# A change to a kernel

A Trainium2 kernel in Tile. Each change is traced through the code before it is run; then its result is given, and at the end why.

## The inputs

From the reference program:

~~~python
D_MODEL = 1024
BATCH = 1
SEQ = 1024
DEPTH = 1
DEC_BATCH = 8
DEC_SEQ = 8
PAST_LEN = 8192
PAGE_SIZE = 128
EPS = 1e-6
POOL_WINDOWS = (2, 4, 8, 16)
N_POOL_GROUPS = len(POOL_WINDOWS)
D_POOL = D_MODEL // 2
POOL_GROUP = D_POOL // N_POOL_GROUPS
POOL_BUF = max(POOL_WINDOWS) - 1
SSM_EXPAND = 2
D_INNER = SSM_EXPAND * D_MODEL
HEAD_DIM = 64
N_HEADS = D_INNER // HEAD_DIM
N_BC_GROUPS = 4
HEADS_PER_GROUP = N_HEADS // N_BC_GROUPS
D_STATE = 128
CONV_W = 4
D_XBC = D_INNER + 2 * N_BC_GROUPS * D_STATE
CHUNK = 128
N_BRANCH = 2
SPLITS = (D_POOL, 2 * D_POOL, 2 * D_POOL + D_INNER, 2 * D_POOL + D_INNER + D_XBC,
          2 * D_POOL + D_INNER + D_XBC + N_HEADS)
IN_COLS = 2 * D_POOL + D_INNER + D_XBC + N_HEADS + N_BRANCH * D_MODEL
kernel_name = "pool_ssd_gated_hybrid_step"
_drawn_inputs = setup_inputs
def setup_inputs(seed: int = 0) -> dict:
    key = jax.random.key(seed)
    ks = jax.random.split(key, 24)
    nrm = lambda k, shape, s: jax.random.normal(k, shape, jnp.float32) * s
    dt0 = jnp.exp(jax.random.uniform(ks[13], (DEPTH, N_HEADS), jnp.float32, np.log(1e-3), np.log(1e-1)))
    return {
        "x_prompt": nrm(ks[0], (BATCH, SEQ, D_MODEL), 1.0),
        "x_sample": nrm(ks[1], (DEC_BATCH, DEC_SEQ, D_MODEL), 1.0),
        "state_pool": nrm(ks[2], (DEPTH, DEC_BATCH, POOL_BUF, D_POOL), 1.0),
        "state_conv": nrm(ks[3], (DEPTH, DEC_BATCH, CONV_W - 1, D_XBC), 1.0),
        "state_ssm": nrm(ks[4], (DEPTH, DEC_BATCH, N_HEADS, HEAD_DIM, D_STATE), 0.5),
        "c_prompt": nrm(ks[5], (BATCH, D_MODEL), 1.0),
        "c_sample": nrm(ks[6], (DEC_BATCH, D_MODEL), 1.0),
        "w_ada": nrm(ks[7], (DEPTH, D_MODEL, 3 * D_MODEL), 0.5 * D_MODEL ** -0.5),
        "b_ada": nrm(ks[8], (DEPTH, 3 * D_MODEL), 0.02),
        "norm_g": 1.0 + nrm(ks[9], (DEPTH, D_MODEL), 0.05),
        "w_in": nrm(ks[10], (DEPTH, D_MODEL, IN_COLS), D_MODEL ** -0.5),
        "conv_w": nrm(ks[11], (DEPTH, CONV_W, D_XBC), CONV_W ** -0.5),
        "conv_b": nrm(ks[12], (DEPTH, D_XBC), 0.02),
        "dt_bias": dt0 + jnp.log(-jnp.expm1(-dt0)),
        "a_log": jnp.log(jax.random.uniform(ks[14], (DEPTH, N_HEADS), jnp.float32, 1.0, 16.0)),
        "d_skip": 1.0 + nrm(ks[15], (DEPTH, N_HEADS), 0.1),
        "ssm_norm_g": 1.0 + nrm(ks[16], (DEPTH, D_INNER), 0.05),
        "pool_w": nrm(ks[17], (DEPTH, N_POOL_GROUPS, POOL_GROUP, POOL_GROUP), POOL_GROUP ** -0.5),
        "pool_scale": 1.0 + nrm(ks[18], (DEPTH, D_POOL), 0.1),
        "w_pool_out": nrm(ks[19], (DEPTH, D_POOL, D_MODEL), D_POOL ** -0.5),
        "w_ssm_out": nrm(ks[20], (DEPTH, D_INNER, D_MODEL), D_INNER ** -0.5),
        "w_o": nrm(ks[21], (DEPTH, D_MODEL, D_MODEL), D_MODEL ** -0.5),
        "final_g": 1.0 + nrm(ks[22], (D_MODEL,), 0.05),
    }
def setup_inputs(seed=0):
    import zlib
    import numpy as np
    out = dict(_drawn_inputs(seed))
    spreads = {}
    factors = {'d_skip': 8.0, 'ssm_norm_g': 7.011, 'pool_scale': 5.987}
    for name, (base, spread) in spreads.items():
        noise = np.random.default_rng([zlib.crc32(name.encode()), seed]).standard_normal(out[name].shape)
        drawn = base * np.exp(spread * noise) if base else spread * noise
        out[name] = __import__('jax').numpy.asarray(drawn.astype(out[name].dtype))
    for name, factor in factors.items():
        out[name] = (out[name] * factor).astype(out[name].dtype)
    return out
~~~

## The kernel

This version passes the check below. Parts that the changes do not touch are left out, as marked.

~~~python
from contextlib import ExitStack
import concourse.bass as bass
import concourse.tile as tile
from concourse import mybir
from concourse.masks import make_identity
from concourse._compat import with_exitstack
F32 = mybir.dt.float32
F32R = mybir.dt.float32r
AF = mybir.ActivationFunctionType
ALU = mybir.AluOpType
PSUM = bass.MemoryType.PSUM
DRAM = bass.MemoryType.DRAM
PRI = 0
# ... lines 14 to 26 stand in the diff
KT = D // P
SEQ = 1024
NB = 8
NS = 64
T = SEQ + NS
DI = 2048
NH = 32
NG = 4
DP = 512
# ... lines 36 to 39 left out
C_UP, C_ZP, C_Z, C_X, C_DT, C_G = 0, 512, 1024, 3072, 6144, 6176
XG = (2, 5, 9)
BLK = tuple((a * 128, min(b * 128, 1088) - a * 128) for a, b in zip((0,) + XG, XG))
GB = ((0, 384), (384, 352), (736, 352))
WINS = (2, 4, 8, 16)
HF, SB = T // 2, T // 4
FAR = 1e30
@with_exitstack
def tile_pool_ssd_step(
    ctx: ExitStack, tc: tile.TileContext,
    x_prompt, x_sample, state_pool, state_conv, state_ssm, c_prompt, c_sample,
    w_ada, b_ada, norm_g, w_in, conv_w, conv_b, dt_bias, a_log, d_skip, ssm_norm_g,
    pool_w, pool_scale, w_pool_out, w_ssm_out, w_o, final_g,
    y_prompt, y_sample, new_pool_p, new_conv_p, new_ssm_p, new_pool_s, new_conv_s, new_ssm_s,
):
    nc = tc.nc
    uid = [0]
    def nm(s):
        uid[0] += 1
        return f"{s}_{uid[0]}"
    cp = ctx.enter_context(tc.tile_pool(name="cp", bufs=1))
    wp = ctx.enter_context(tc.tile_pool(name="wp", bufs=3))
    sm = ctx.enter_context(tc.tile_pool(name="sm", bufs=2))
    dr = ctx.enter_context(tc.tile_pool(name="dr", bufs=1, space=DRAM))
    psA = ctx.enter_context(tc.tile_pool(name="psA", bufs=3, space=PSUM))
    psB = ctx.enter_context(tc.tile_pool(name="psB", bufs=5, space=PSUM))
    kept = []
    def open_(name, bufs, side="left"):
        cm = tc.tile_pool(name=name, bufs=bufs, side=side, reuse_waits="tile")
        kept.append(cm)
        return cm.__enter__()
    def close(n=1):
        for _ in range(n):
            kept.pop().__exit__(None, None, None)
    hp = open_("hp", 8)
    hs = open_("hs", 3)
    pa = open_("pa", 1)
    right = tc.tile_pool(name="tf", bufs=1, side="right", reuse_waits="tile")
    tfp = right.__enter__()
    def G(shape=(P, T), dt=F32):
        return hp.tile(list(shape), dt, tag="G", name=nm("G"), bufs=8)
    def R(shape=(P, T), dt=F32):
        return hs.tile(list(shape), dt, tag="R", name=nm("R"), bufs=3)
    def Y4(pool, dt=F32R):
        return pool.tile([P, 4, T], dt, tag="Y", name=nm("Y"), bufs=2)
    def PB():
        return psB.tile([P, 512], F32, tag="ps", name=nm("ps"))
    def PA():
        return psA.tile([P, 512], F32, tag="mm", name=nm("mm"))
    def const(shape, name, dt=F32):
        return cp.tile(shape, dt, tag=name, name=name)
    load = nc.sync.dma_start
    store_ = nc.scalar.dma_start
    mm = nc.tensor.matmul
    act = nc.scalar.activation
    V = nc.vector
    ident = const([P, P], "ident")
    make_identity(nc, ident)
    blk = const([NS, NB], "blk")
    nc.gpsimd.memset(blk, 1.0)
    nc.gpsimd.affine_select(blk, blk, [[-8, NB]], ALU.is_ge, 0.0, base=0, channel_multiplier=1)
    nc.gpsimd.affine_select(blk, blk, [[8, NB]], ALU.is_ge, 0.0, base=7, channel_multiplier=-1)
    ones = const([P, P], "ones")
    nc.gpsimd.memset(ones, 1.0)
    eps = const([P, 1], "eps")
    nc.gpsimd.memset(eps, EPS)
# ... lines 106 to 108 left out
    c9 = R([NB + 1, D])
    store_(c9[0:1, :], c_prompt)
    store_(c9[1:NB + 1, :], c_sample)
    vb = sm.tile([44, P], F32, tag="stc", name="vb", bufs=4)
    store_(vb[0:16, :], b_ada[0, 0:2048].rearrange("(m p) -> m p", p=P))
    store_(vb[16:24, :], norm_g[0].rearrange("(m p) -> m p", p=P))
    store_(vb[24:40, :], ssm_norm_g[0].rearrange("(m p) -> m p", p=P))
    store_(vb[40:44, :], pool_scale[0].rearrange("(m p) -> m p", p=P))
    act(c9, c9, AF.Silu)
    scT = const([P, KT, 32], "scT")
    nc.gpsimd.memset(scT, 0.0)
    ps = PB()
    for k in range(KT):
        nc.tensor.transpose(ps[:, k * 9:k * 9 + 9], c9[:, k * P:(k + 1) * P], ident[:9, :9])
    V.tensor_copy(scT[:, :, 0:9], ps[:, :72].rearrange("p (k b) -> p k b", b=9))
    vT = const([P, 44], "vT")
    ps = PB()
    nc.tensor.transpose(ps[:, :44], vb, ident[:44, :44])
    V.tensor_copy(vT, ps[:, :44])
    V.tensor_scalar(vT[:, 8:16], vT[:, 8:16], 1.0, None, ALU.add)
    pscl = vT[:, 40:44]
    def split(raw, kept=None, ncols=P):
        hi = wp.tile([P, 4, P], F32R, tag="whi", name=nm("whi"), bufs=4)
        lo = wp.tile([P, 4, P], F32R, tag="wlo", name=nm("wlo"), bufs=4)
        ins = act(hi[:, :, :ncols], raw[:, :, :ncols], AF.Copy)
        if kept is not None:
            kept.append(ins.ins)
        nc.gpsimd.tensor_tensor(lo[:, :, :ncols], raw[:, :, :ncols], hi[:, :, :ncols].bitcast(F32), ALU.subtract)
        return hi, lo
    def raw_(shape=(P, 4, P)):
        return pa.tile(list(shape), F32, tag="raw", name=nm("raw"), bufs=RAW)
    def prep(src, nk):
        out = []
        with tc.high_priority(PRI):
            for k0 in range(0, nk, 4):
                raw = raw_()
                load(raw, src[k0 * P:(k0 + 4) * P, :].rearrange("(k p) c -> p k c", p=P))
                out.append(split(raw))
        return out
    def wcols(c0):
        return lambda: prep(w_in[0, :, c0:c0 + P], KT)
    xr = []
    xbig = [Y4(hs, F32), Y4(hs, F32)]
    ss = const([P, 9], "ss")
    rs = const([P, 9], "rs")
    hh_ = [None] * KT
    hl_ = [None] * KT
    def x_load(i):
        n = P if i < 8 else NS
# ... lines 158 to 278 stand in the diff
    def gemm_(w, rh, rl, nk, done, blocks=GB):
        for o, n in blocks:
            ps = PA()
            for k in range(nk):
                hi, lo = w[k // 4]
                a, b = hi[:, k % 4, :], lo[:, k % 4, :]
                mm(ps[:, :n], a, rh[k][:, o:o + n], start=(k == 0), stop=False)
                mm(ps[:, :n], a, rl[k][:, o:o + n], start=False, stop=False)
                mm(ps[:, :n], b, rh[k][:, o:o + n], start=False, stop=(k == nk - 1))
            with tc.high_priority(PRI):
                done(o, n, ps)
            yield
    dtb = const([P, 2], "dtb")
    Dv = const([P, 16], "Dv")
    cvT = pa.tile([P, 120], F32, tag="cvT", name="cvT")
    def late_loads():
        va = sm.tile([120, P], F32, tag="stc", name="va", bufs=4)
        load(va[0:96, :], conv_w[0].rearrange("k (m p) -> (k m) p", p=P))
        load(va[96:120, :], conv_b[0].rearrange("(m p) -> m p", p=P))
        V.memset(dtb, 0.0)
# ... lines 299 to 304 stand in the diff
        nc.tensor.transpose(ps[:, :120], va, ident[:120, :120])
        nc.tensor.transpose(ps[:, 120:136], dx.rearrange("m h r -> m (h r)"), ident[:16, :16])
        V.tensor_copy(cvT, ps[:, :120])
        V.tensor_copy(Dv, ps[:, 120:136])
    def dram(name, shape, dt=F32):
        return dr.tile(list(shape), dt, tag=name, name=name)
    acs_d, E_d, dts_d = dram("acs_d", [9, NH, P]), dram("E_d", [NH, NS]), dram("dts_d", [P, T])
    yp_d = dram("yp", [P, 4, T])
    gs_d = [dram(f"gs{m}", [P, T]) for m in range(8)]
    gp_d = [dram(f"gp{m}", [P, T]) for m in range(8)]
    m1_d = [dram(f"m1{m}", [P, T]) for m in range(8)]
    z_d = [dram(f"z{g}", [P, 4, T]) for g in range(NG)]
    xbc_d = [dram(f"xbc{g}", [P, 6, T]) for g in range(NG)]
    ys_d = [dram(f"ys{g}", [P, 4, NS]) for g in range(NG)]
    wp_d = [dram(f"wp{m}", [P, 2, 4, P]) for m in range(8)]
    ws_d = [[dram(f"ws{g}{m}", [P, 2, 4, P]) for m in range(8)] for g in range(NG)]
    def behind(engine):
        return tc.issue_after(next(i for i in reversed(nc.cur_bb.bb.instructions) if i.engine == engine))
    def splits():
        jobs = [(w_pool_out[0, :, m * P:(m + 1) * P], None, wp_d[m]) for m in range(8)]
        jobs += [(w_ssm_out[0, g * 512:(g + 1) * 512, m * P:(m + 1) * P], 24 + 4 * g, ws_d[g][m])
                 for g in range(NG) for m in range(8)]
        raws, made = {}, [0]
        def paced():
            return highs[min(made[0] + 3, len(highs) - 1)]
        def begin(n):
            raws[n] = gas[0].tile([P, 4, P], F32, tag="pw", name=nm("pw"), bufs=2)
            with tc.issue_after(paced()):
                store_(raws[n], jobs[n][0].rearrange("(k p) c -> p k c", p=P))
        def halve(n):
            raw, gain = raws[n], jobs[n][1]
            hi = gas[0].tile([P, 4, P], F32R, tag="ph", name=nm("ph"), bufs=1)
            with tc.issue_after(paced()):
                if gain is not None:
                    for k in range(4):
                        act(raw[:, k], raw[:, k], AF.Copy, scale=vT[:, gain + k:gain + k + 1])
                act(hi, raw, AF.Copy)
                store_(jobs[n][2][:, 0], hi.bitcast(F32))
            nc.gpsimd.tensor_tensor(raw.bitcast(F32R), raw, hi.bitcast(F32), ALU.subtract)
        def end(n):
            with behind(mybir.EngineType.SP):
                load(jobs[n][2][:, 1], raws.pop(n))
        at = {}
        for n in range(len(jobs)):
            for f, step in ((end, 5), (begin, 0), (halve, 3)):
                at.setdefault(n * 18 // 5 + step, []).append((f, n))
        for t in range(max(at) + 1):
            made[0] += 1
            for f, n in sorted(at.get(t, ()), key=lambda x: x[1]):
# ... lines 354 to 357 left out
    def ready(d):
        def ws():
            with tc.high_priority(PRI):
                hi, lo = wtiles()
                load(hi.bitcast(F32), d[:, 0])
                load(lo.bitcast(F32), d[:, 1])
            return [(hi, lo)]
        return ws
# ... lines 366 to 371 left out
    def combine():
# ... lines 373 to 377 left out
        def part(lst, k, src, gps=False):
# ... lines 379 to 400 left out
    def pair_w(c0, c1, pri):
        def run():
            with tc.high_priority(pri):
                raws = []
                for j in range(2):
                    r = pa.tile([P, 4, 2, P], F32, tag="rawA", name=nm("rawA"), bufs=3)
# ... lines 407 to 442 left out
    def product(w, A, use):
        for s in range(2):
            turn[0] ^= 1
            p = (PA if turn[0] else PB)()[:, :SB]
            for k in range(4):
                hi, lo = w[0][:, k], w[1][:, k]
# ... lines 449 to 454 left out
    def strassen(w, d0, d1):
        def tmp(tag):
            return pa.tile([P, 2, SB], F32, tag=tag, name=nm(tag))
        def add(x, y):
            return lambda s, p: V.tensor_tensor(y[:, s], x[:, s], p, ALU.add)
        def out(d, o, x, buf, op=ALU.add):
# ... lines 461 to 483 left out
    def pair(c0, c1, f0, f1, pri=PRI):
        def run(w):
            w, prep = w
# ... lines 487 to 519 left out
    def to_dram(func, dst):
        yield
        def done(o, n, comb, buf):
            s = (o % HF) // SB
            comb(buf[:, s])
            act(buf[:, s], buf[:, s], func)
            if s:
                store_(dst[:, o + n - HF:o + n], buf.rearrange("p s n -> p (s n)"))
        yield done
    def dt_w():
        raw = pa.tile([P, KT, NH], F32, tag="rawA", name="dtw", bufs=3)
        load(raw, w_in[0, :, C_DT:C_DT + NH].rearrange("(k p) c -> p k c", p=P))
        return raw
    def dt_unit(w):
# ... lines 534 to 551 left out
    def u_unit(gi):
# ... lines 553 to 559 left out
        us = small([P, NB, 23], "us", 1)
        def done(o, n, comb, buf):
            e = min(o + n, SEQ) - o
            comb(up[:, 15 + o:15 + o + e], 0, e)
            if e < n:
                comb(us[:, :, 15:23], e, n, lambda t: t.rearrange("p (b t) -> p b t", t=8))
        yield done
        V.memset(up[:, 0:15], 0.0)
        ps = PB()
        nc.tensor.transpose(ps[:, :120], stp, ident[:120, :120])
        V.tensor_copy(us[:, :, 0:15], ps[:, :120].rearrange("p (b t) -> p b t", t=15))
        u64 = sm.tile([P, NB, 8], F32, tag="rsm", name=nm("u64"))
        act(u64, us[:, :, 15:23], AF.Copy)
        u15 = sm.tile([P, 27], F32, tag="t27", name=nm("u15"))
        act(u15[:, 0:15], up[:, SEQ:SEQ + 15], AF.Copy)
        yield
        a, av = up, us
        ab = [GA([P, T]) for _ in range(2)]
        for l in range(L):
# ... lines 579 to 581 left out
            bv = small([P, NB, 23], "bv", 2)
# ... lines 583 to 588 left out
        V.scalar_tensor_tensor(d[:, :SEQ], a[:, 15:15 + SEQ], 1.0 / wn, up[:, 15:15 + SEQ], ALU.mult, ALU.subtract)
        e = sm.tile([P, 15], F32, tag="edge", name=nm("edge"), bufs=1)
        V.tensor_tensor(e[:, :wn - 1], a[:, 15:15 + wn - 1], rc[:, :wn - 1], ALU.mult)
        V.tensor_tensor(d[:, :wn - 1], e[:, :wn - 1], up[:, 15:15 + wn - 1], ALU.subtract)
        V.scalar_tensor_tensor(d[:, SEQ:].rearrange("p (b t) -> p b t", t=8), av[:, :, 15:], 1.0 / wn,
                               us[:, :, 15:], ALU.mult, ALU.subtract)
        yield 1
        ps = PB()
# ... lines 597 to 599 left out
        act(o15, ps[:15, :P], AF.Copy)
        act(o64, ps[:NS, P:2 * P], AF.Copy)
        store_(new_pool_p[0, 0, :, gi * P:(gi + 1) * P], o15)
        store_(new_pool_s[0, :, 7:15, gi * P:(gi + 1) * P], o64)
        y = up[:, :T]
        for o, n in BLK:
            ps = PB()
            mm(ps[:, :n], pwt, d[:, o:o + n], start=True, stop=True)
            act(y[:, o:o + n], ps[:, :n], AF.Copy, scale=pscl[:, gi:gi + 1])
        yp_[gi] = y
        yield 1
    def zp_unit(gi):
        yield
        sz = GA([P, T])
        def done(o, n, comb, buf):
            comb(sz[:, o:o + n])
            act(sz[:, o:o + n], sz[:, o:o + n], AF.Silu)
        yield done
        yield
# ... lines 619 to 638 stand in the diff
        yield
        rp = GA([P, CW_])
        seg = rp[:, SEQ + 3:CW_].rearrange("p (b t) -> p b t", t=11)
        V.memset(rp[:, 0:3], 0.0)
        ps = PB()
        nc.tensor.transpose(ps[:, :24], stc, ident[:24, :24])
        act(seg[:, :, 0:3], ps[:, :24].rearrange("p (b t) -> p b t", t=3), AF.Copy)
        def done(o, n, comb, buf):
            e = min(o + n, SEQ) - o
            comb(rp[:, 3 + o:3 + o + e], 0, e)
            if e < n:
                comb(seg[:, :, 3:11], e, n, lambda t: t.rearrange("p (b t) -> p b t", t=8))
        yield done
        t27 = sm.tile([P, 27], F32, tag="t27", name=nm("t27"))
        act(t27[:, 0:24].rearrange("p (s t) -> p s t", t=3),
            rp[:, SEQ:SEQ + 88].rearrange("p (s t) -> p s t", t=11)[:, :, 0:3], AF.Copy)
        act(t27[:, 24:27], rp[:, SEQ + 88:SEQ + 91], AF.Copy)
        n = CW_ - 3
        d = GA([P, CW_])
        act(d[:, :n], rp[:, 0:n], AF.Identity, scale=cvT[:, mc:mc + 1], bias=cvT[:, 96 + mc:97 + mc])
        yield
        for k in range(1, 4):
            V.scalar_tensor_tensor(d[:, :n], rp[:, k:k + n], cvT[:, 24 * k + mc:24 * k + mc + 1], d[:, :n],
                                   ALU.mult, ALU.add)
            if k < 3:
                yield 1
        s64 = sm.tile([P, NB, 8], F32, tag="rsm", name=nm("s64"))
        act(d[:, :SEQ], d[:, :SEQ], AF.Silu)
        act(s64, d[:, SEQ + 3:CW_].rearrange("p (b t) -> p b t", t=11)[:, :, 0:8], AF.Silu)
        store_(dst[:, :SEQ], d[:, :SEQ])
        store_(dst[:, SEQ:], s64.rearrange("p b t -> p (b t)"))
        ps = PB()
        nc.tensor.transpose(ps[:27, :P], t27, ident)
        o27 = sm.tile([27, P], F32, tag="o27", name=nm("o27"))
        act(o27, ps[:27, :P], AF.Copy)
        store_(new_conv_p[0, 0, :, mc * P:(mc + 1) * P], o27[0:3])
        store_(new_conv_s[0, :, :, mc * P:(mc + 1) * P], o27[3:27])
        yield 1
    gate_d = dram("gate_d", [NB + 1, D])
    sel9 = const([P, NB + 1], "sel9")
# ... lines 679 to 681 left out
    def gate_unit(half):
        c = slice(2 * D + half * 512, 2 * D + half * 512 + 512)
        def ws():
            out = []
            for j in range(4):
                w = GA([P, 2, 512])
                load(w, w_ada[0, 2 * j * P:(2 * j + 2) * P, c].rearrange("(k p) c -> p k c", p=P))
                out.append(w)
            return out
        def run(w):
            bg = GA([P, 512])[:NB + 1]
            load(bg, b_ada[0, c].partition_broadcast(NB + 1))
            pg = PB()
            for kk in range(2):
                for r in range(4):
                    k = 4 * kk + r
                    mm(pg[32 * r:32 * r + 32, :], scT[:, k, :], w[k // 2][:, k % 2], start=(kk == 0), stop=(kk == 1))
            gs = pa.tile([P, 512], F32, tag="c2", name=nm("gs"))
# ... lines 700 to 781 left out
        ps = PB()
# ... lines 783 to 830 left out
    def spt(shape, tag, bufs, dt=F32):
        return sp.tile(list(shape), dt, tag=tag, name=nm(tag), bufs=bufs)
    def ssd_samples(g):
# ... lines 834 to 851 left out
        px = PB()
# ... lines 853 to 868 left out
        for hf in range(2):
# ... lines 870 to 872 left out
            px = PB()
# ... lines 874 to 961 left out
    def ckt(shape, tag, bufs=2):
# ... lines 963 to 982 left out
    def chunk(g, c):
# ... lines 984 to 998 left out
        px = PB()
        for q in range(4):
            nc.tensor.transpose(px[:, q * P:(q + 1) * P], xb[:, q], ident)
        pbc = PB()
        nc.tensor.transpose(pbc[:, :P], Bf, ident)
        mm(pbc[:, P:2 * P], Bf, Cf, start=True, stop=True)
        if c > 0:
            act(pbc[:, 2 * P:3 * P], Cf, AF.Copy)
        pxv = px.rearrange("p (h d) -> p h d", d=64)
        heads = slice(8 * g, 8 * g + 8)
        xd = ckt([P, 8, 64], "xd", 2)
        V.tensor_tensor(xd, pxv, dtT[:, c, heads].unsqueeze(2).to_broadcast([P, 8, 64]), ALU.mult)
        xw = ckt([P, 8, 64], "xw", 1)
        V.tensor_tensor(xw, pxv, wdT[:, c, heads].unsqueeze(2).to_broadcast([P, 8, 64]), ALU.mult)
        V.tensor_tensor(dec, dec, pbc[:, P:2 * P].unsqueeze(1).to_broadcast([P, 8, P]), ALU.mult)
        if c > 0:
            V.tensor_tensor(cE, cE, pbc[:, 2 * P:3 * P].unsqueeze(1).to_broadcast([P, 8, P]), ALU.mult)
        bt = ckt([P, P], "bt", 2)
        act(bt, pbc[:, :P], AF.Copy)
        xD = ckt([P, 4, P], "xD")
        for q in range(4):
            act(xD[:, q], xb[:, q], AF.Copy, scale=Dv[:, 4 * g + q:4 * g + q + 1])
        yield
        if c == 0:
            yh[g], yl[g] = [Y4(hs if g % 2 else hp) for _ in range(2)]
        pu = PB()
        mm(pu, bt, xw.rearrange("p h d -> p (h d)"), start=True, stop=True)
        pi = inner(xd, dec, P, *((hst[g], cE) if c > 0 else ()))
        hn = ckt([P, 512], "hst", 2)
        if c == 0:
            act(hn, pu, AF.Copy)
        else:
            nc.gpsimd.tensor_tensor(hn.rearrange("p (h d) -> p h d", d=64), hst[g].rearrange("p (h d) -> p h d", d=64),
                                    Elb[:, c, heads].unsqueeze(2).to_broadcast([P, 8, 64]), ALU.mult)
# ... lines 1033 to 1037 left out
        if c == NC - 1:
            pt = PB()
# ... lines 1040 to 1042 left out
            act(fo, pt.rearrange("p (q n) -> p q n", n=P), AF.Copy)
            store_(new_ssm_p[0, 0, 8 * g:8 * g + 8].rearrange("(q h) p n -> (h p) q n", h=2), fo)
    def p_split():
        ph, pl = Y4(hs), Y4(hs)
        ph_.extend(ph[:, gi] for gi in range(4))
        pl_.extend(pl[:, gi] for gi in range(4))
        for gi in range(4):
            load(pl[:, gi].bitcast(F32), yp_d[:, gi])
        yield
        for gi in range(4):
            act(ph[:, gi], pl[:, gi].bitcast(F32), AF.Copy)
        yield
        for gi in range(4):
            y = pl[:, gi].bitcast(F32)
            (nc.gpsimd if gi % 2 == 0 else V).tensor_tensor(pl[:, gi], y, ph[:, gi].bitcast(F32), ALU.subtract)
# ... lines 1058 to 1073 stand in the diff
        nxt = 0
        done_w = 0
        for i, (pf, run) in enumerate(units):
            if pf is not None:
                while nxt < len(widx) and nxt <= done_w + ahead:
                    pend[widx[nxt]] = units[widx[nxt]][0]()
                    nxt += 1
                done_w += 1
                it = run(pend.pop(i))
                for _ in it or ():
                    if beside is not None:
# ... lines 1085 to 1089 left out
    def plain(f):
        return (None, lambda w: f())
    def weave(main, side):
        out, j = [], 0
        for i, u in enumerate(main):
            out.append(u)
# ... lines 1096 to 1099 left out
    def to_conv():
        nonlocal right
        right.__exit__(None, None, None)
        right = tc.tile_pool(name="ga", bufs=1, side="right", reuse_waits="tile")
        gas.append(right.__enter__())
    def to_ssd():
# ... lines 1106 to 1109 left out
        right_all.append(sd_cm)
        def one(shape, name):
            return sd.tile(shape, F32, tag=name, name=name, bufs=1)
        mask, maskS, blkS = one([P, P], "mask"), one([NS, NB, 8], "maskS"), one([NS, NS], "blkS")
        dtT, acT, wdT = one([P, 9, NH], "dtT"), one([P, 9, NH], "acT"), one([P, 9, NH], "wdT")
        wd3, blk3, Elb = one([96, 2, NH], "wd3"), one([96, 4], "blk3"), one([P, NC, NH], "Elb")
        right = tc.tile_pool(name="sp", bufs=2, side="right", reuse_waits="tile")
        sp = right.__enter__()
        dt_steps.append(dt_end())
        next(dt_steps[0])
# ... lines 1120 to 1129 stand in the diff
    pre = splits()
    units.append(plain(lambda: [None for _ in pre]))
    units.append(plain(to_ssd))
    acc = [None] * 8
    yh, yl = [None] * NG, [None] * NG
    run_units(units, 1, lambda: next(pre, None))
    side = iter([it for g in range(NG) for it in [ssd_samples(g)] * SSTEPS])
    due, made_ = [0.0], [0]
    FIRST = 8
    def samples_beside():
        due[0] += 1
        if due[0] == 7 * LAST - 4:
            with behind(mybir.EngineType.SP):
# ... lines 1143 to 1151 stand in the diff
                next(seq[1])
                first_ws[1] = ready(wp_d[1])()
                next(seq[2])
        if due[0] == 7 * LAST:
            with behind(mybir.EngineType.DVE):
                next(p_in)
        if due[0] <= FIRST:
            next(dt_steps[0], None)
            return
        while made_[0] < (due[0] - FIRST) * 4 * SSTEPS / (7 * LAST - FIRST - SPARE):
# ... lines 1162 to 1164 left out
            next(next(side, iter(())), None)
    SPARE = 7
    def to_chunks():
        nonlocal right, ca
        right.__exit__(None, None, None)
        right = tc.tile_pool(name="ca", bufs=3, side="right", reuse_waits="tile")
        ca = right.__enter__()
        right_all.append(right)
        seq.extend(chunk(g, c) for g in range(NG) for c in range(NC))
        next(seq[0])
    first_ws, first_g = {}, []
# ... lines 1176 to 1178 left out
    for it in side:
        next(it, None)
    if not seq:
        to_chunks()
    for _ in p_in:
# ... lines 1184 to 1186 left out
    right = tc.tile_pool(name="ck", bufs=2, side="right", reuse_waits="tile")
    ck = right.__enter__()
    sq_acc = hs.tile([P, T], F32, tag="sq", name="sq_acc", bufs=1)
    def P_unit(m):
        def run(w):
            if m == 0:
                sg = first_g[0]
            else:
                sg = R()
                with behind(mybir.EngineType.SP):
                    load(sg, gp_d[m])
            def done(o, n, ps):
                V.tensor_tensor(sg[:, o:o + n], ps[:, :n], sg[:, o:o + n], ALU.mult)
            yield from gemm_(w, ph_, pl_, 4, done)
            store_(m1_d[m], sg)
        return (ready(wp_d[m]), run)
    def S_unit(g, m, done):
        def run(w):
            rh = [yh[g][:, q] for q in range(4)]
            rl = [yl[g][:, q] for q in range(4)]
            yield from gemm_(w, rh, rl, 4, done(m))
        return (ready(ws_d[g][m]), run)
    def s_done(m):
        if acc[m] is None:
            acc[m] = G()
            def done(o, n, ps, a=acc[m]):
                act(a[:, o:o + n], ps[:, :n], AF.Copy)
        else:
            def done(o, n, ps, a=acc[m]):
                V.tensor_tensor(a[:, o:o + n], ps[:, :n], a[:, o:o + n], ALU.add)
        return done
    prods = []
    for m in range(8):
        prods.append(P_unit(m))
# ... lines 1221 to 1224 left out
    def pieces():
        ws = first_ws
# ... lines 1227 to 1233 left out
    wo_d = [dram(f"wo{k}", [P, 2, D]) for k in range(8)]
    def wo_splits():
        raws = {}
        for n in range(18):
            if n < 16:
                raws[n] = ck.tile([P, 512], F32, tag="pw", name=nm("pw"), bufs=2)
                load(raws[n], w_o[0, n // 2 * P:n // 2 * P + P, n % 2 * 512:n % 2 * 512 + 512])
            if n > 1:
                load(wo_d[(n - 2) // 2][:, 1, n % 2 * 512:n % 2 * 512 + 512], raws.pop(n - 2))
            yield
            if n < 16:
                hi = ck.tile([P, 512], F32R, tag="ph", name=nm("ph"), bufs=1)
                act(hi, raws[n], AF.Copy)
                store_(wo_d[n // 2][:, 0, n % 2 * 512:n % 2 * 512 + 512], hi.bitcast(F32))
                nc.gpsimd.tensor_tensor(raws[n].bitcast(F32R), raws[n], hi.bitcast(F32), ALU.subtract)
            yield
    wos = wo_splits()
    RATE = 2.56
    FRONT = 4
    def products(t):
        nonlocal made
# ... lines 1255 to 1261 stand in the diff
    for _ in range(FRONT):
        next(pc_)
    next(seq[0])
    for i in range(len(seq)):
        if i > 2:
            next(wos, None)
        if i + 1 < len(seq):
            next(seq[i + 1])
        products(i + 0.4)
        if i > 2:
            next(wos, None)
        next(seq[i], None)
        if i % NC == 3:
            sample_end(i // NC)
        if i + 3 < len(seq):
            next(seq[i + 3])
        if i + 2 < len(seq):
            next(seq[i + 2])
        products(i + 1.0)
# ... lines 1281 to 1287 stand in the diff
    close(1)
    mp = ctx.enter_context(tc.tile_pool(name="mp", bufs=8, side="right", reuse_waits="tile"))
    mq = open_("mq", 5)
    def M(shape=(P, T), dt=F32):
        return mq.tile(list(shape), dt, tag="m", name=nm("m"))
    def M8(shape, dt=F32R):
        return mp.tile(list(shape), dt, tag="m8", name=nm("m8"))
    rs9 = rs
    ps = PB()
    for c in range(9):
        n = min(P, T - c * P)
        mm(ps[:n, c:c + 1], sq_acc[:, c * P:c * P + n], ones[:, 0:1], start=True, stop=True)
    for n, c in ((P, slice(0, 8)), (NS, slice(8, 9))):
        act(rs9[:n, c], ps[:n, c], AF.Sqrt, bias=eps[:n], scale=1.0 / DI)
        V.reciprocal(rs9[:n, c], rs9[:n, c])
    rstd = [PB() for _ in range(3)]
    for c in range(9):
        n = min(P, T - c * P)
        dg = sm.tile([P, P], F32, tag="stc", name=nm("dg"), bufs=4)[:n, :n]
        V.tensor_scalar(dg, ident[:n, :n], rs9[:n, c:c + 1], None, ALU.mult)
        mm(rstd[c // 4][:, c % 4 * P:c % 4 * P + n], ones[:n, :], dg, start=True, stop=True)
    wo, mh, ml = [None] * 8, [None] * 8, [None] * 8
    w4 = [Y4(hp), Y4(hp)]
    pso = [PB(), PB()]
    samples = []
    def wo_prep(k, mem):
        if k < 4:
            hi, lo = w4[0][:, k, :D], w4[1][:, k, :D]
        else:
            hi, lo = mem((P, D), F32R), mem((P, D), F32R)
        load(hi.bitcast(F32), wo_d[k][:, 0])
        load(lo.bitcast(F32), wo_d[k][:, 1])
        wo[k] = (hi, lo)
    def m_split(k, mem):
        sh = sm.tile([P, P], F32R, tag="stc", name=nm("sh"), bufs=4)
        act(sh[:, 0:NS], acc[k][:, SEQ:], AF.Copy)
        V.tensor_tensor(sh[:, NS:P], acc[k][:, SEQ:], sh[:, 0:NS].bitcast(F32), ALU.subtract)
        def sample_mm():
            for part in wo[k]:
                for half in range(2):
                    mm(pso[half], sh, part[:, half * 512:half * 512 + 512],
                       start=(k == 0 and part is wo[k][0]), stop=(k == 7 and part is wo[k][1]))
        samples.append(sample_mm)
        hi, lo = mem((P, SEQ), F32R), mem((P, SEQ), F32R)
        for o, n in (((0, 384), (384, 384), (768, 256)) if k == 7 else ((0, SEQ),)):
            act(hi[:, o:o + n], acc[k][:, o:o + n], AF.Copy)
            V.tensor_tensor(lo[:, o:o + n], acc[k][:, o:o + n], hi[:, o:o + n].bitcast(F32), ALU.subtract)
        mh[k], ml[k] = hi, lo
    def m_done(m):
        r = R()
        load(r, gs_d[m])
        for j, ps in enumerate(rstd):
            s = slice(512 * j, min(512 * j + 512, T))
            V.tensor_tensor(r[:, s], ps[:, :s.stop - s.start], r[:, s], ALU.mult)
# ... lines 1342 to 1344 left out
        def done(o, n, ps):
            s = slice(o, o + n)
            V.tensor_tensor(a[:, s], ps[:, :n], a[:, s], ALU.add)
            if m < 7:
                s = slice(0, T)
                if o + n < T:
                    return
            V.tensor_tensor(a[:, s], a[:, s], r[:, s], ALU.mult)
            (nc.gpsimd if m < 7 else V).tensor_tensor(a[:, s], a[:, s], mt[:, s], ALU.add)
# ... lines 1354 to 1369 left out
    slots = [y[:, q] for y in y4 for q in range(4)]
    def late(shape, dt=F32R):
# ... lines 1372 to 1379 left out
        return wp.tile([P, 512], F32, tag=tag, name=nm("half"), bufs=4)
# ... lines 1381 to 1388 left out
    for half in range(2):
# ... lines 1390 to 1399 left out
        for half in range(2):
# ... lines 1401 to 1405 left out
        for half in range(2):
# ... lines 1407 to 1409 left out
        act(xs_, gsm, AF.Square, accum_out=sso[:, 8:9])
        yield
        ps = PB()
# ... lines 1413 to 1416 left out
        for half in range(2):
            store_(ysr[:, half * 512:half * 512 + 512], gsm[64 * half:64 * half + 64])
    sample = sample_rows()
    for i in range(8):
        if i > 0:
            next(sample, None)
        xt = M((P, D))
# ... lines 1424 to 1429 left out
        rl = sso[:, i:i + 1]
# ... lines 1431 to 1468 left out
def kernel(**inputs):
# ... lines 1470 to 1474 left out
    for name in _INS:
        a = _np.ascontiguousarray(inputs[name])
        arrays[f"in_{name}"] = a
        args.append(nc.dram_tensor(f"in_{name}", a.shape, mybir.dt.from_np(a.dtype), kind="ExternalInput").ap())
    for i, (shape, dtype) in enumerate(_OUTS):
        dt = mybir.dt.from_np(_np.dtype(dtype))
        args.append(nc.dram_tensor(f"out_{i}", shape, dt, kind="ExternalOutput").ap())
# ... lines 1482 to 1485 left out
~~~

## The check

Each version is built for the chip and then run in the instruction-level simulator with its race detector on. The run must end, and the outputs must be finite and agree with the reference within bounds. A version can fail by a data race, a semaphore race, a deadlock, NaN or inf, wrong values, a read of memory that it has not written, or a refusal by the build. The simulator fills memory that was never written with NaN and refuses most reads of bytes that still belong to an earlier tile. Tile gives a tile its slot at its first write; tiles of one tag take their slots in the order in which the code first writes them, while other ready work may be reordered; a deadlock over slots is found when the kernel is built.

## Change 1, to the kernel above

~~~diff
--- before.py
+++ after.py
@@ -14,13 +14,6 @@
 PRIO = 2000
 PW = (1,)
 RAW = 3
-DIR = 1
-LAG = 1
-SQ = (1, 3, 5, 7, 7, 7, 7)
-WK = 7
-XT = {11: (0, 1), 12: (2, 3), 13: (4, 5), 15: (6, 7)}
-PLO = (1, 3, 5, 7)
-TLAG = 2
 TCKW = dict(schedule_with_timeline_sim=True)
 P = 128
 D = 1024
@@ -158,121 +151,87 @@
         xt = R([P, D]) if i == 8 else xbig[i // 4][:, i % 4, :D]
         load(xt[:n], x_prompt[0, i * P:(i + 1) * P, :] if i < 8 else x_sample.rearrange("b t d -> (b t) d"))
         xr.append((xt, n))
-    def x_norm(g3):
-        for i in range((0, *XG)[g3], XG[g3]):
-            xt, n = xr[i]
-            sqj = pa.tile([P, D], F32, tag="rawA", name=nm("sqj"), bufs=3)
-            with (tc.issue_after(h_ins[SQ[i - XG[0]]].ins) if g3 else ExitStack()):
-                act(sqj[:n], xt[:n], AF.Square, accum_out=ss[:n, i:i + 1])
-            act(rs[:n, i:i + 1], ss[:n, i:i + 1], AF.Sqrt, bias=eps[:n], scale=1.0 / D)
-            V.reciprocal(rs[:n, i:i + 1], rs[:n, i:i + 1])
-            V.tensor_scalar(xt[:n], xt[:n], rs[:n, i:i + 1], None, ALU.mult)
+    def x_norm(i):
+        xt, n = xr[i]
+        sqj = pa.tile([P, D], F32, tag="rawA", name=nm("sqj"), bufs=3)
+        act(sqj[:n], xt[:n], AF.Square, accum_out=ss[:n, i:i + 1])
+        act(rs[:n, i:i + 1], ss[:n, i:i + 1], AF.Sqrt, bias=eps[:n], scale=1.0 / D)
+        V.reciprocal(rs[:n, i:i + 1], rs[:n, i:i + 1])
+        V.tensor_scalar(xt[:n], xt[:n], rs[:n, i:i + 1], None, ALU.mult)
+    tf = [None] * KT
     def x_turn(g3, k):
+        if g3 == 0:
+            tf[k] = tfp.tile([P, T], F32, tag="tf", name=nm("tf"), bufs=8)
         px = PB()
         c = 0
         for i in range((0, *XG)[g3], XG[g3]):
             xt, n = xr[i]
             nc.tensor.transpose(px[:, c:c + n], xt[:n, k * P:(k + 1) * P], ident[:n, :n])
             c += n
-        return px
-    for i in range(XG[0]):
-        x_load(i)
-    wraw = {}
+        o = BLK[g3][0]
+        if (k + g3) % 2:
+            act(tf[k][:, o:o + c], px[:, :c], AF.Copy)
+        else:
+            V.tensor_copy(tf[k][:, o:o + c], px[:, :c])
+    pm, wraw = [None] * 2, {}
     wbig = [Y4(hp, F32), Y4(hp, F32)]
-    for k in range(KT):
-        if k == WK:
-            w_first = [wcols(C_G + D)(), prep(w_in[0, 0:512, C_G + D + P:C_G + D + 2 * P], 4)]
-        for half in range(2):
-            wraw[k, half] = wbig[k // 2][:, 2 * k % 4 + half, :D] if k < 4 else G((P, D))
-            load(wraw[k, half], w_ada[0, k * P:(k + 1) * P, half * D:(half + 1) * D])
-    x_norm(0)
-    tf = [None] * KT
-    def x0_turn(k, after=None):
-        with (tc.issue_after(after.ins) if after is not None else ExitStack()):
-            px = x_turn(0, k)
-        w = BLK[0][1]
-        tf[k] = tfp.tile([P, T], F32, tag="tf", name=nm("tf"), bufs=8)
-        if k % 2:
-            act(tf[k][:, :w], px[:, :w], AF.Copy)
-        else:
-            V.tensor_copy(tf[k][:, :w], px[:, :w])
-    for k in range(KT):
-        if all(k not in v for v in XT.values()):
-            x0_turn(k)
-    pm = [PB(), PB()]
-    for k in range(KT):
-        for half in range(2):
-            for j in range(4):
-                a_ins = mm(pm[half][32 * j:32 * j + 32, :256], scT[:, k, :], wraw[k, half][:, j * 256:j * 256 + 256],
-                           start=(k == 0), stop=(k == KT - 1))
-            for kx in XT.get(2 * k + half, ()):
-                x0_turn(kx, a_ins)
-    for i in range(XG[0], XG[1]):
-        x_load(i)
-    w_first[1] += prep(w_in[0, 512:1024, C_G + D + P:C_G + D + 2 * P], 4)
-    for i in range(XG[1], XG[2]):
-        x_load(i)
     md = const([P, 16, 9], "md")
-    for half in range(2):
+    def ada_load(part, k):
+        w = wbig[k // 4][:, k % 4, :D] if part == 0 else G((P, D))
+        wraw[part, k] = w.rearrange("p (s c) -> p s c", s=2)
+        load(wraw[part, k], w_ada[0, k * P:(k + 1) * P, 0:2 * D].rearrange("p (s h c) -> p s h c", s=2, h=2)[:, :, part])
+    def ada_mm(part, k):
+        if k == 0:
+            pm[part] = PB()
+        for j in range(4):
+            mm(pm[part][32 * j:32 * j + 32, :256], scT[:, k, :], wraw[part, k][:, j // 2, j % 2 * 256:j % 2 * 256 + 256],
+               start=(k == 0), stop=(k == KT - 1))
+    def ada_end(part):
         mr = pa.tile([P, 256], F32, tag="rawA", name=nm("mr"), bufs=3)
-        act(mr, pm[half][:, :256], AF.Copy)
+        act(mr, pm[part][:, :256], AF.Copy)
         ps = PB()
         for i in range(2):
             nc.tensor.transpose(ps[:, i * P:(i + 1) * P], mr[:, i * P:(i + 1) * P], ident)
-        m8 = slice(8 * half, 8 * half + 8)
-        V.tensor_tensor(md[:, m8].rearrange("p (j i) b -> p j i b", i=2),
-                        ps[:, :256].rearrange("p (i j b) -> p j i b", i=2, j=4)[:, :, :, 0:9],
-                        vT[:, m8].rearrange("p (j i) -> p j i", i=2).unsqueeze(3).to_broadcast([P, 4, 2, 9]), ALU.add)
-        if half:
-            V.tensor_tensor(md[:, m8], md[:, m8], vT[:, 16:24].unsqueeze(2).to_broadcast([P, 8, 9]), ALU.mult)
-    h_ins = []
+        pv = ps[:, :256].rearrange("p (i j b) -> p j i b", i=2, j=4)
+        for s in (1, 0):
+            m4 = slice(8 * s + 4 * part, 8 * s + 4 * part + 4)
+            V.tensor_tensor(md[:, m4].rearrange("p (j i) b -> p j i b", i=2), pv[:, 2 * s:2 * s + 2, :, 0:9],
+                            vT[:, m4].rearrange("p (j i) -> p j i", i=2).unsqueeze(3).to_broadcast([P, 2, 2, 9]), ALU.add)
+            if s:
+                V.tensor_tensor(md[:, m4], md[:, m4],
+                                vT[:, 16 + 4 * part:20 + 4 * part].unsqueeze(2).to_broadcast([P, 4, 9]), ALU.mult)
     hb = []
-    def hl_tile(k):
-        return hb[1][:, k] if k < 4 else G((P, T), F32R)
-    def h_group(g3):
+    def h_tile(k, j):
+        if not hb:
+            hb.extend(Y4(hp) for _ in range(2))
+        return hb[j][:, k] if k < 4 else G((P, T), F32R)
+    def h_make(g3, k):
         o, w = BLK[g3]
         e = min(o + w, SEQ) - o
-        los = {}
-        def low(k):
-            los[k] = (nc.gpsimd if k in PLO else V).tensor_tensor(
-                hl_[k][:, o:o + w], tf[k][:, o:o + w], hh_[k][:, o:o + w].bitcast(F32), ALU.subtract)
-        for k in range(KT):
-            t = tf[k][:, o:o + w]
-            if g3 == 0:
-                if k == 0:
-                    hb.extend(Y4(hp) for _ in range(2))
-                hh_[k] = hb[0][:, k] if k < 4 else G((P, T), F32R)
-                src = t
-            else:
-                src = x_turn(g3, k)
-            hi = hh_[k][:, o:o + w]
-            sc, sh = md[:, 8 + k], md[:, k]
-            direct = g3 == 0 and k < DIR
-            if direct:
-                ins = act(hi, src[:, :w], AF.Identity, scale=sc[:, 0:1], bias=sh[:, 0:1])
-            with (tc.issue_after(los[k - TLAG].ins) if k - TLAG in los and g3 == 0 else ExitStack()):
-                if g3 and k % 2:
-                    act(t[:, :e], src[:, :e], AF.Identity, scale=sc[:, 0:1], bias=sh[:, 0:1])
-                else:
-                    V.tensor_scalar(t[:, :e], src[:, :e], sc[:, 0:1], sh[:, 0:1], ALU.mult, ALU.add)
-            if e < w:
-                ts_ = t[:, e:w].rearrange("p (b i) -> p b i", i=8)
-                V.tensor_tensor(ts_, src[:, e:w].rearrange("p (b i) -> p b i", i=8),
-                                sc[:, 1:9].unsqueeze(2).to_broadcast([P, NB, 8]), ALU.mult)
-                V.tensor_tensor(ts_, ts_, sh[:, 1:9].unsqueeze(2).to_broadcast([P, NB, 8]), ALU.add)
-            if not direct:
-                ins = act(hi, t, AF.Copy)
-            if g3 == 0:
-                h_ins.append(ins)
-                if k >= LAG:
-                    hl_[k - LAG] = hl_tile(k - LAG)
-                    low(k - LAG)
-            else:
-                low(k)
-        if g3 == 0:
-            for k in range(KT - LAG, KT):
-                hl_[k] = hl_tile(k)
-                low(k)
+        if hh_[k] is None:
+            hh_[k], hl_[k] = h_tile(k, 0), h_tile(k, 1)
+        t = tf[k][:, o:o + w]
+        hi = hh_[k][:, o:o + w]
+        sc, sh = md[:, 8 + k], md[:, k]
+        if e == w:
+            act(hi, t, AF.Identity, scale=sc[:, 0:1], bias=sh[:, 0:1])
+        V.tensor_scalar(t[:, :e], t[:, :e], sc[:, 0:1], sh[:, 0:1], ALU.mult, ALU.add)
+        if e < w:
+            ts_ = t[:, e:w].rearrange("p (b i) -> p b i", i=8)
+            V.tensor_tensor(ts_, ts_, sc[:, 1:9].unsqueeze(2).to_broadcast([P, NB, 8]), ALU.mult)
+            V.tensor_tensor(ts_, ts_, sh[:, 1:9].unsqueeze(2).to_broadcast([P, NB, 8]), ALU.add)
+            act(hi, t, AF.Copy)
+        (nc.gpsimd if k % 2 else V).tensor_tensor(hl_[k][:, o:o + w], t, hi.bitcast(F32), ALU.subtract)
+    line = [0, {}]
+    def in_line(engines, begin=False):
+        traced = nc.cur_bb.bb.instructions
+        for i in traced[len(traced) if begin else line[0]:]:
+            if i.engine in engines:
+                if i.engine in line[1]:
+                    tc.add_manual_dep(i, line[1][i.engine], mybir.DependencyInfo(
+                        mybir.DependencyClass.NoSync, mybir.DependencyReason.DATA), reason="in_line")
+                line[1][i.engine] = i.name
+        line[0] = len(traced)
     def gemm(w, rh, rl, nk, done, blocks=GB):
         for _ in gemm_(w, rh, rl, nk, done, blocks):
             pass
@@ -299,6 +258,7 @@
         load(dtb[0:NH, 0:1], dt_bias[0].rearrange("(h o) -> h o", o=1))
         dk = sm.tile([16, 2], F32, tag="rsm", name="dk")
         load(dk, d_skip[0].rearrange("(m h) -> m h", h=2))
+        yield
         dx = sm.tile([16, 2, 64], F32, tag="stc", name="dx", bufs=4)
         V.tensor_copy(dx, dk.unsqueeze(2).to_broadcast([16, 2, 64]))
         ps = PB()
@@ -619,20 +579,129 @@
         V.tensor_tensor(sz, yp_[gi], sz, ALU.mult)
         store_(yp_d[:, gi], sz)
         yield 1
-    def first_unit(w):
+    def first():
+        ET = mybir.EngineType
+        every = (ET.PE, ET.Activation, ET.DVE, ET.Pool, ET.SP)
+        in_line(every, True)
+        raws = {}
+        def w_load(t, j):
+            raws[t, j] = raw_()
+            c = C_G + D + t * P
+            load(raws[t, j], w_in[0, j * 512:(j + 1) * 512, c:c + P].rearrange("(k p) c -> p k c", p=P))
+        w = {}
+        def w_split(t, j):
+            w[t, j] = split(raws[t, j])
+        banks = {}
+        def products(bi, t, ks):
+            o, n = BLK[bi]
+            if (bi, t) not in banks:
+                banks[bi, t] = (PB if (bi, t) in ((1, 1), (2, 0)) else PA)()[:, :n]
+            ps = banks[bi, t]
+            for k in ks:
+                hi, lo = w[t, k // 4]
+                a, b = hi[:, k % 4, :], lo[:, k % 4, :]
+                rh, rl = hh_[k][:, o:o + n], hl_[k][:, o:o + n]
+                mm(ps, a, rh, start=(k == 0), stop=False)
+                mm(ps, a, rl, start=False, stop=False)
+                mm(ps, b, rh, start=False, stop=(k == KT - 1))
         tags = iter(("s1", "u2", "u3", "c2", "s1", "u2"))
-        def sink(dst):
-            def done(o, n, ps):
-                buf = pa.tile([P, HF], F32, tag=next(tags), name=nm("g0"))
-                act(buf[:, :n], ps[:, :n], AF.Sigmoid)
-                store_(dst[:, o:o + n], buf[:, :n])
-            return done
-        dn = [sink(gs_d[0]), sink(gs_d[1])]
+        def done(bi, t):
+            o, n = BLK[bi]
+            buf = pa.tile([P, HF], F32, tag=next(tags), name=nm("g0"))
+            act(buf[:, :n], banks[bi, t], AF.Sigmoid)
+            store_(gs_d[t][:, o:o + n], buf[:, :n])
+        for i in range(5):
+            x_load(i)
+        for k in range(KT):
+            ada_load(0, k)
+            if k == KT - 2:
+                w_load(0, 0)
+        w_load(1, 0)
+        for i in range(5, 9):
+            x_load(i)
+        for k in range(6):
+            ada_load(1, k)
+        w_load(0, 1)
+        x_norm(0)
+        x_norm(1)
+        ada_mm(0, 0)
+        ada_mm(0, 1)
+        x_turn(0, 0)
+        x_turn(0, 1)
+        x_norm(2)
+        ada_mm(0, 2)
+        x_turn(0, 2)
+        x_turn(0, 3)
+        x_norm(3)
+        ada_mm(0, 3)
+        x_norm(4)
+        ada_mm(0, 4)
+        x_turn(1, 0)
+        x_turn(1, 1)
+        ada_mm(0, 5)
+        x_turn(1, 2)
+        x_turn(1, 3)
+        ada_mm(0, 6)
+        x_turn(0, 4)
+        x_turn(0, 5)
+        w_split(0, 0)
+        ada_mm(0, 7)
+        ada_end(0)
+        for k in range(2):
+            h_make(0, k)
+        w_split(1, 0)
+        for k in range(2, 4):
+            h_make(0, k)
+        w_load(1, 1)
+        for k in range(6, 8):
+            ada_load(1, k)
+        late = late_loads()
+        next(late)
+        products(0, 0, range(4))
+        x_norm(5)
+        h_make(1, 0)
+        h_make(1, 1)
+        products(0, 1, range(4))
+        ada_mm(1, 0)
+        h_make(1, 2)
+        h_make(1, 3)
+        x_norm(6)
+        products(1, 0, range(4))
+        ada_mm(1, 1)
+        ada_mm(1, 2)
+        x_norm(7)
+        x_norm(8)
+        x_turn(0, 6)
+        x_turn(0, 7)
+        products(1, 1, range(4))
+        ada_mm(1, 3)
+        for k in range(4):
+            x_turn(2, k)
+            h_make(2, k)
+        x_turn(1, 4)
+        x_turn(1, 5)
+        products(2, 0, range(4))
+        ada_mm(1, 4)
+        ada_mm(1, 5)
+        x_turn(1, 6)
+        x_turn(1, 7)
+        w_split(0, 1)
+        x_turn(2, 4)
+        x_turn(2, 5)
+        ada_mm(1, 6)
+        w_split(1, 1)
+        x_turn(2, 6)
+        x_turn(2, 7)
+        ada_mm(1, 7)
+        ada_end(1)
+        next(late, None)
         for bi in range(3):
-            if bi:
-                h_group(bi)
+            for k in range(4, 8):
+                h_make(bi, k)
             for t in range(2):
-                gemm(w[t], hh_, hl_, KT, dn[t], blocks=(BLK[bi],))
+                products(bi, t, range(4 if bi < 2 or t == 0 else 0, 8))
+                done(bi, t)
+        in_line(every)
     def conv_unit(mc, dst):
         stc = sm.tile([24, P], F32, tag="stc", name=nm("stc"), bufs=4)
         load(stc, state_conv[0, :, :, mc * P:(mc + 1) * P].rearrange("b t c -> (b t) c"))
@@ -1058,16 +1127,6 @@
         yield
     ph_, pl_ = [], []
     p_in = p_split()
-    line = [0, None]
-    def in_line(begin=False):
-        traced = nc.cur_bb.bb.instructions
-        for i in traced[len(traced) if begin else line[0]:]:
-            if i.engine == mybir.EngineType.PE:
-                if line[1] is not None:
-                    tc.add_manual_dep(i, line[1], mybir.DependencyInfo(
-                        mybir.DependencyClass.NoSync, mybir.DependencyReason.DATA), reason="in_line")
-                line[1] = i.name
-        line[0] = len(traced)
     def run_units(units, ahead=1, beside=None):
         pend = {}
         widx = [i for i, u in enumerate(units) if u[0] is not None]
@@ -1120,10 +1179,8 @@
     dt_steps = []
     right_all = []
     sd = sp = mask = maskS = blkS = dtT = acT = wdT = wd3 = blk3 = Elb = None
-    h_group(0)
-    x_norm(1)
-    x_norm(2)
-    units = [(lambda: w_first, first_unit), plain(late_loads), (dt_w, dt_unit), plain(combine), plain(to_conv),
+    first()
+    units = [(dt_w, dt_unit), plain(combine), plain(to_conv),
              light[0], gate_unit(0), light[1], gate_unit(1)]
     units.append(plain(lambda: load(new_pool_s[0, :, 0:7, :], state_pool[0, :, 8:15, :])))
     units += weave(heavy, light[2:-LAST])
@@ -1143,9 +1200,9 @@
                 next(p_in)
         if due[0] == 7 * LAST - 3:
             with behind(mybir.EngineType.SP):
-                first_ws[0] = ready(wp_d[0])()
                 first_g.append(R())
                 load(first_g[0], gp_d[0])
+                first_ws[0] = ready(wp_d[0])()
         if due[0] == 7 * LAST - 2:
             next(p_in)
             with behind(mybir.EngineType.SP):
@@ -1255,7 +1312,7 @@
         while made < RATE * t:
             next(pc_, None)
             made += 1
-    in_line(True)
+    in_line((mybir.EngineType.PE,), True)
     with behind(mybir.EngineType.Activation):
         for i in (0, 1):
             next(seq[i])
@@ -1281,7 +1338,7 @@
     for it in (pc_, wos):
         for _ in it:
             pass
-    in_line()
+    in_line((mybir.EngineType.PE,))
     right.__exit__(None, None, None)
     while right_all:
         right_all.pop().__exit__(None, None, None)
~~~

### Trace

**Step 1. Hunks in order.**
- Constants `DIR`, `LAG`, `SQ`, `WK`, `XT`, `PLO`, `TLAG` are removed.
- `x_norm` takes a single `i`. `x_turn` now allocates `tf[k]` and copies the PSUM bank itself.
- The w_ada products split into two column halves: `ada_load`, `ada_mm`, `ada_end` (hp tags Y and G, psB, `md`).
- `h_make(g3, k)` replaces `h_group`. `in_line` moves up and takes a set of engines.
- `late_loads` gains a `yield`.
- `first()` replaces `first_unit` (tags raw, whi/wlo, psA/psB, s1/u2/u3/c2, DRAM `gs_d`).
- The old `in_line` goes. `units` loses its first unit and `plain(late_loads)`.
- `first_g` is loaded before `first_ws[0]`. The two later `in_line` calls pass `(PE,)`.

**Step 2. Does the column split land in the right `md` entries?** The source is `"p (s h c) -> p s h c", s=2, h=2`, so c=512, and `[:, :, part]` gives [128,2,512], which matches `wraw`. For j=3, part=1, `ada_mm` reads s=1, columns 256..511 of that half, which is w_ada column 1024+512+256=1792, block 14. In `ada_end`, pv has (i=2, j=4, b=32). For s=1, `pv[:, 2:4]` at j'=1, i=0 goes to `md` index 12+2=14. The bias `vT[:, m4]` has the same index, and its columns 8:16 already carry +1. The gain `vT[:, 16+4*part:20+4*part]` fits [P,4,9]. For j=0, part=0 the block is 0. Blocks 0..3 and 8..11 come from part 0, exactly what `h_make` with k<4 reads.

**Step 3. Accumulation flags in `pm`.** Four matmuls with `start=(k == 0)` write partitions 32j..32j+31 of one bank. The Trainium skill states that such a start clears the bank only in the 32-partition quadrants written, so the four groups do not disturb each other. `scT` is 32 columns wide with the tail zeroed, so all 32 rows are written before `act(mr, pm[part][:, :256])`.

**Step 4. Is every operand of the hand-written order produced first?** `x_turn(0, k)` needs rows 0 and 1: `x_norm(0)`, `x_norm(1)` precede. `x_turn(1, 0)` needs rows 2..4: `x_norm(4)` stands just above, past `ada_mm(0, 4)`. `x_turn(2, k)` needs 5..8: `x_norm(8)` precedes. Counting calls, g3=0 gets k=0..3, 4,5, 6,7; g3=1 gets 0..3, 4,5, 6,7; g3=2 gets 0..3, 4,5, 6,7. Each k has its g3=0 call first, so `tf[k]` exists. Columns are 0..255, 256..639, 640..1087, filling all 1088. `h_make(*, 0..3)` comes after `ada_end(0)`, and k=4..7 only after `ada_end(1)`.

**Step 5. `h_make` arithmetic.** Blocks 0 and 1 have e==w. ACT reads raw `t` into `hi`, then VectorE rewrites `t` in place; the write-after-read is a tracked dependency. ACT rounds its fused multiply-add once, VectorE perhaps twice, but `hl = t - hi` absorbs the difference. Block 2 has w=448, e=384; the 64 sample columns use the [P,8,8] broadcasts, and then `act(hi, t, AF.Copy)` covers all 448. GpSimd's operands are all SBUF.

**Step 6. Can the full in-order chain deadlock over slots?** `in_line(every)` links each engine's instructions in code order, so a cycle needs a tile whose slot is freed only by a later line.
- hp Y, 2 slots: `wbig` is last read by `ada_mm(0, 7)`; `hb` is first written in `h_make(0, 0)`, later.
- G, 8 slots: six plus two `ada_load(1, k)`. The eight `h_tile` tiles for k=4..7 come after `ada_mm(1, 7)`.
- raw, 3 slots: (0,0), (1,0), (0,1). `w_load(1, 1)` follows `w_split(0, 0)` and `w_split(1, 0)`.
- whi/wlo, 4 each: exactly four splits.
- tf: eight tiles, `bufs=8`. rawA: `sqj` and `mr` are short-lived.
- stc, 4: `va` stays until its transpose, `dx` joins it; fits.

**Step 7. PSUM slots.** psA has three: (0,0), (0,1), (1,0) stay open; (2,1) is first written in the last loop, after `done(0, 0)` has read its bank. psB has five: `pm[1]`, (1,1) and (2,0) stay open together, leaving two for `x_turn`. In `ada_end(1)` the count is `pm[1]`, (1,1), (2,0), `ps` = 4. The late `ps` makes three. A long-lived `pm[0]` beside many `x_turn` banks would be fatal only under strict rotation; slots come from a free pool.

**Step 8. Open accumulations.** `products(0, 0, range(4))` starts at k=0 and resumes at 4..7 later. Each group has a bank of its own, so another group's start cannot clear its bits. For bi=2, t=1 the range is 0..7, so `start` is set there as well. The last product at k=7 sets `stop`. `w[t, 1]` is split before any k≥4. `done` runs six times and `tags` has six names; s1 and u2 repeat behind their stores.

**Step 9. Generator and names.** `next(late)` issues the loads, and `next(late, None)` after `ada_end(1)` runs the transposes filling `cvT` and `Dv`. No printed later caller treats `late_loads` as a plain function. `products`, `done` and `late` inside `first` are local, so the outer ones are unaffected. Whether left-out lines use a removed constant is not visible.

**Step 10. Unit prefetch.** Formerly the first trip prefetched the first unit and `dt_w`, and `dt_unit` then prefetched light[0]. Now trip 0 prefetches `dt_w` and light[0], both before `to_conv`. `gate_unit(0)`'s `GA` tiles are requested at light[0]'s trip, after `to_conv` filled `gas`. The rawA count is 1 for dt plus two raws printed in `pair_w`: three.

**Step 11. The rest.** Swapping `first_g` and `first_ws[0]` reorders independent SP loads. An R-slot wait by `first_g` is not shown to depend on `first_ws`. `line[1]` keeps `first`'s last PE name, so the chunk chain gains one edge to a much earlier instruction: forward only, no cycle.

**Step 12. Weighing.** The riskiest new access is the reuse of G and of psB under a forced order on five engines. Code order is itself a legal order: `ada_mm(1, 7)` precedes `h_make(bi, 4)`, and psB peaks within five. No fault is found; a pass is expected, with a slot deadlock as the residual risk.

Verdict before the run: it passes the check (chance of passing: 86 in 100).

### Result

The version passed the check.

## Why change 1 passed

A near version deadlocked:

~~~text
DeadlockException: Deadlock detected!
Tile mm_70_586 (needed by I-587, InstMatmult from kernel.py::604) is waiting for a slot of tag 'mm' of pool 'psA' (bufs=3); all of that tag's slots are held by mm_51_421, mm_53_445, mm_56_474.
If the tiles on a line above must be live at the same time, raise bufs= for their tag or give some of them another tag.
  line 1539, in kernel: with tile.TileContext(nc, **TCKW) as tc:
~~~

From that version to this one:

~~~diff
--- before.py
+++ after.py
@@ -596,5 +596,5 @@
             o, n = BLK[bi]
             if (bi, t) not in banks:
-                banks[bi, t] = (PB if (bi, t) == (1, 1) else PA)()[:, :n]
+                banks[bi, t] = (PB if (bi, t) in ((1, 1), (2, 0)) else PA)()[:, :n]
             ps = banks[bi, t]
             for k in ks:
~~~

The deciding place is PSUM tag `mm` of `psA`, which has `bufs=3`, under an order that `in_line(every)` fixes on five engines. Before the last loop, `first()` opens five accumulations: (0, 0), (0, 1), (1, 0), (1, 1) and (2, 0). Each stays open, since k=4..7 is added only in the closing loop and only `done` reads the bank.

`(PB if (bi, t) in ((1, 1), (2, 0)) else PA)()` puts three of them in `psA` and two in `psB`. The sixth, (2, 1), is first written after `done(0, 0)`, `done(0, 1)` and `done(1, 0)`. In `psB`, `pm[1]`, (1, 1) and (2, 0) leave two of five banks for `x_turn`, whose banks the copies free at once.

The near version kept (2, 0) in `PA`. Its message shows a matmul's tile `mm_70_586` waiting while `mm_51_421`, `mm_53_445` and `mm_56_474` hold all three slots. These are (2, 0) waiting on (0, 0), (0, 1) and (1, 0): counted from the diff's hunk header, line 604 is the first `mm` in `products`, and in the near version these four groups are the first that `products` puts in `psA`, in that order. Their release needs matmuls that the PE chain places after `products(2, 0, range(4))`, so the wait closes on itself.

The rule comes from the code, `bufs=3` plus the `in_line` edges, and the message confirms it. That build gave no program.

On a chip. No chip run of this version is shown, and a pass in the simulator leaves that open.

The trace in hindsight. Step 7 decided it: it counted three open `psA` banks and the sixth group's late first write, and found `pm[1]`, (1, 1) and (2, 0) in `psB` with two banks left. Recounted, these hold: five groups are open before the last loop, and five `done` calls precede (2, 1), three of them on `psA` banks.

Step 10's rawA count and the kind of unit in light[0] rested partly on left-out lines, as did step 9's doubt about removed constants and step 11's about `first_g`. The pass settles these for the build and simulator, together with the residual doubt of a slot deadlock in step 12.

To carry over. When a change forces code order on an engine and leaves several PSUM accumulations open, count the open tiles per tag against `bufs` at each new group's first write. Check that every release needed comes earlier in that forced order.
